# A change to a kernel

A Trainium2 kernel in raw Bass. Each change is traced through the code before it is run; then its result is given, and at the end why.

## The inputs

From the reference program:

~~~python
D_MODEL = 1024
BATCH = 1
SEQ = 256
DEPTH = 2
CHUNK = 64
N_MIXERS = 2
RMS_EPS = 1e-6
SWA_WINDOW = 128
SWA_CHUNKS = SWA_WINDOW // CHUNK
A_HEADS = 16
A_KV_HEADS = 4
A_GROUP = A_HEADS // A_KV_HEADS
A_HEAD_DIM = 64
A_Q_DIM = A_HEADS * A_HEAD_DIM
A_KV_DIM = A_KV_HEADS * A_HEAD_DIM
A_QKV_DIM = A_Q_DIM + 2 * A_KV_DIM
B_QK_HEADS = 8
B_V_HEADS = 16
B_HEAD_DIM = 128
B_QK_DIM = B_QK_HEADS * B_HEAD_DIM
B_V_DIM = B_V_HEADS * B_HEAD_DIM
B_CONV_DIM = 2 * B_QK_DIM + B_V_DIM
B_IN_DIM = B_CONV_DIM + B_V_DIM + 2 * B_V_HEADS
CONV_WIDTH = 4
D_FF_DENSE = 2816
N_EXPERTS = 8
TOP_K = 2
D_FF_EXPERT = 3584
kernel_name = 'hybrid_swa_sink_gdn_moe_trunk'
_drawn_inputs = setup_inputs
def setup_inputs(seed: int = 0) -> dict:
    key = jax.random.key(seed)
    ks = jax.random.split(key, 24)
    n_a = (DEPTH + 1) // 2
    n_b = DEPTH // 2
    f32 = jnp.float32
    def w(k, shape, fan_in):
        return jax.random.normal(k, shape, f32) * (fan_in ** -0.5)
    dt = jnp.exp(jax.random.uniform(ks[9], (n_b, B_V_HEADS), f32, np.log(1e-3), np.log(1e-1)))
    return {
        'x': jax.random.normal(ks[0], (BATCH, SEQ, D_MODEL), f32),
        'norm_g': 1.0 + 0.02 * jax.random.normal(ks[1], (DEPTH, 2, D_MODEL), f32),
        'final_norm_g': 1.0 + 0.02 * jax.random.normal(ks[2], (D_MODEL,), f32),
        'attn_w_qkv': w(ks[3], (n_a, D_MODEL, A_QKV_DIM), D_MODEL),
        'attn_b_qkv': 0.02 * jax.random.normal(ks[4], (n_a, A_QKV_DIM), f32),
        'attn_sinks': 0.5 * jax.random.normal(ks[5], (n_a, A_HEADS), f32),
        'attn_w_o': w(ks[6], (n_a, A_Q_DIM, D_MODEL), A_Q_DIM),
        'dn_w_in': w(ks[7], (n_b, D_MODEL, B_IN_DIM), D_MODEL),
        'dn_conv_w': w(ks[8], (n_b, CONV_WIDTH, B_CONV_DIM), CONV_WIDTH),
        'dn_a_log': jnp.log(jax.random.uniform(ks[10], (n_b, B_V_HEADS), f32, 1.0, 16.0)),
        'dn_dt_bias': dt + jnp.log(-jnp.expm1(-dt)),
        'dn_norm_g': 1.0 + 0.02 * jax.random.normal(ks[11], (n_b, B_HEAD_DIM), f32),
        'dn_w_o': w(ks[12], (n_b, B_V_DIM, D_MODEL), B_V_DIM),
        'ffn_w_gate': w(ks[13], (n_a, D_MODEL, D_FF_DENSE), D_MODEL),
        'ffn_w_up': w(ks[14], (n_a, D_MODEL, D_FF_DENSE), D_MODEL),
        'ffn_w_down': w(ks[15], (n_a, D_FF_DENSE, D_MODEL), D_FF_DENSE),
        'moe_w_router': w(ks[16], (n_b, D_MODEL, N_EXPERTS), D_MODEL),
        'moe_w_gate': w(ks[17], (n_b, N_EXPERTS, D_MODEL, D_FF_EXPERT), D_MODEL),
        'moe_w_up': w(ks[18], (n_b, N_EXPERTS, D_MODEL, D_FF_EXPERT), D_MODEL),
        'moe_w_down': w(ks[19], (n_b, N_EXPERTS, D_FF_EXPERT, D_MODEL), D_FF_EXPERT),
    }
def setup_inputs(seed=0):
    import zlib
    import numpy as np
    out = dict(_drawn_inputs(seed))
    spreads = {}
    factors = {}
    for name, (base, spread) in spreads.items():
        noise = np.random.default_rng([zlib.crc32(name.encode()), seed]).standard_normal(out[name].shape)
        drawn = base * np.exp(spread * noise) if base else spread * noise
        out[name] = jnp.asarray(drawn.astype(out[name].dtype))
    for name, factor in factors.items():
        out[name] = (out[name] * factor).astype(out[name].dtype)
    return out
~~~

## The kernel

This version passes the check below. Parts that the changes do not touch are left out, as marked.

~~~python
from contextlib import ExitStack
import numpy as np
import concourse.bass as bass
from concourse import mybir
ALU = mybir.AluOpType
ACT = mybir.ActivationFunctionType
F32 = mybir.dt.float32
F32R = mybir.dt.float32r
I32 = mybir.dt.int32
U32 = mybir.dt.uint32
AX_X = mybir.AxisListType.X
P = 128
SEQ = 256
TB = SEQ // P
# ... lines 15 to 23 left out
QK_DIM, V_DIM, BH = 1024, 2048, 128
# ... lines 25 to 29 left out
NE = 8
FFE = 3584
ECH = 4
TILE, TILES = 32, 3
SLOTS = TILE * TILES
PASSES = -(-SEQ // SLOTS)
TURNS = PASSES * NE
BIG = 1e30
PANEL = 2048
# ... lines 39 to 41 left out
def table():
# ... lines 43 to 52 left out
    parts["iota32"] = j % TILE + 0 * i
    parts["dump"] = np.where(j < TILES, 4 * (2 * SEQ + TILE * j + i % TILE), 0) + i // TILE
# ... lines 55 to 60 left out
def alibi():
    slope = np.exp2(-8.0 * np.arange(1, HEADS + 1, dtype=np.float32) / HEADS)
    dist = np.abs(np.arange(CHUNK)[:, None] + CHUNK - np.arange(2 * CHUNK)[None, :]).astype(np.float32)
    a = -(slope.reshape(PAIRS, 2, 1, 1) * dist).transpose(1, 2, 0, 3).reshape(P, PAIRS, 2 * CHUNK)
    first = a.copy()
    first[:, :, :CHUNK] = -BIG
    return np.ascontiguousarray(np.stack([first, a]).astype(np.float32).reshape(2, P, PAIRS * P))
def trunk(nc, x, norm_g, final_norm_g, w_qkv, b_qkv, sinks, w_o, w_in, conv_w, a_log, dt_bias, dn_norm_g,
          dn_w_o, f_gate, f_up, f_down, w_router, e_gate, e_up, e_down, tab, ali, out):
    sems = {}
# ... lines 71 to 76 stand in the diff
        return nc.alloc_sbuf_tensor_at(name, [parts, n], dt, offset=base + int(kb * KB))
    raw = at("raw", RAW * PANEL, 0)
    whi = at("whi", SPLIT * PANEL, 48, F32R)
    wlo = at("wlo", SPLIT * PANEL, 72, F32R)
    ring = [at(f"ring{n}", PANEL, kb) for n, kb in enumerate((96, 104, 24, 32, 40, 0, 8, 16, 48, 72, 56, 80, 64, 88))]
    xhi = at("xhi", 2048, 96, F32R)
    xlo = at("xlo", 2048, 104, F32R)
    X = at("X", TB * D, 112)[:, :].rearrange("p (b d) -> p b d", b=TB)
    tabs = at("tabs", 10 * P, 120)
    par = at("par", 964, 128)
    S = at("S", GH * BH, 131.875)[:, :].rearrange("p (h d) -> p h d", h=GH)
# ... lines 88 to 129 left out
    sel32 = at("sel32", TB * P, W0 + 21)[:, :].rearrange("p (b s) -> p b s", b=TB)
    picked = at("picked", D, W0 + 16)
    rowcol = at("rowcol", 4, W0 + 30.125)
    next_rows = at("next_rows", 2 * TILES, W0 + 30.25, I32)
    gather_rows = next_rows[:, TILES:2 * TILES]
    scatter_rows = at("scatter_rows", TILES, W0 + 30.3125, I32)
    dest = at("dest", TB * TURNS, W0 + 30.5)[:, :].rearrange("p (b e) -> p b e", b=TB)
    tilerow = at("tilerow", TB * TURNS * 2 * TILES, W0 + 30.75)[:, :].rearrange("p (b e t) -> p b e t", b=TB, t=2 * TILES)
    over1, over2, pos32 = (at(n_, TB * (TURNS + 1), W0 + kb)[:, :].rearrange("p (b e) -> p b e", b=TB)
                           for n_, kb in (("over1", 32), ("over2", 32.25), ("pos32", 32.5)))
# ... lines 140 to 142 left out
    xg = xg_rows[:, :].rearrange("p (t k s) -> p t k s", t=TILES, k=KT)
    ylast = at("ylast", TILES * 256, W0 + 26)
    yrow = at("yrow", TILES * 256, W0 + 33)
    zeros = at("zeros", D, W0 + 0)
    chosen = at("chosen", 2 * TB * D, W0 + 0)[:, :].rearrange("p (k b d) -> p k b d", k=2, b=TB)
    esil = at("esil", TILES * 512, W0 + 36)[:, :].rearrange("p (t c) -> p t c", t=TILES)
    ehid = at("ehid", TILES * 256, W0 + 57)
    ehT = [at(f"ehT{n}", TILES * 256, W0 + 60 + 3 * n) for n in range(2)]
    selr = at("selr", TB * TILES * P, W0 + 54)[:, :].rearrange("p (b t s) -> p b t s", b=TB, t=TILES)
    selTr = at("selTr", TB * TILES * P, W0 + 66)
    late = at("late", 2 * P, W0 + 70)
    iota32, dump = late[:, 0:P], late[:, P:P + 2 * TILES]
# ... lines 155 to 176 left out
    pos = small(TB * (TURNS + 1)).rearrange("p (b e) -> p b e", b=TB)
# ... lines 178 to 183 left out
    own, earlier = ranks[:, 0:3 * NE], ranks[:, 3 * NE:6 * NE]
# ... lines 185 to 192 left out
    with ExitStack() as ctx:
        def sem(name):
            if name not in sems:
                sems[name] = ctx.enter_context(nc.semaphore(name))
            return sems[name]
# ... lines 198 to 203 left out
        def wide(w, n0):
            for half in range(2):
                panels.append((w[half * 512:half * 512 + 512, n0:n0 + 512].rearrange("(k p) n -> p k n", p=P), 4))
        def narrow(w, n0):
            panels.append((w[:, n0:n0 + 256].rearrange("(k p) n -> p k n", p=P), 8))
# ... lines 209 to 211 left out
        for n0 in QKV_COLS:
            wide(w_qkv, n0)
# ... lines 214 to 226 left out
        def project_panel(g, m):
# ... lines 228 to 230 left out
            else:
                n0, half = 2 * QK_DIM + m // 4 * V_DIM + g * 512, m % 2
                panels.append((w_in[half * 512:half * 512 + 512, n0:n0 + 512].rearrange("(k p) n -> p k n", p=P), 4))
# ... lines 234 to 248 left out
        P_MOE = len(panels)
        EP = FFE // 256 * 3
        assert EP % RING == 0 and P_MOE % RAW == 3 and P_MOE % SPLIT == 0
        HEAD = 8
        B_MOE = P_MOE + HEAD
        AHEAD_OF_LOOP = RING - HEAD
        dense_landed = [16 * len(range(n, P_MOE, RAW)) for n in range(RAW)] + list(LANDED_ONCE)
        def expert_slot(n):
            return ring[(n - P_MOE) % RING]
        def expert_landed(n, done):
            r = n - P_MOE
            return landed[r % RING], done * (16 * EP // RING) + (dense_landed[r % RING] + 16 * (r // RING + 1))
# ... lines 261 to 264 left out
        class Split:
            def __init__(self, one):
                self.one, self.n = one, 0
            def upto(self, n):
                while self.n <= min(n, P_MOE - 1):
                    self.one(self.n, self.n)
                    self.n += 1
        def last_turn(engine):
            again = engine.value_load(npass[0:1, 0:1], min_val=0, max_val=PASSES - 1)
            return again * NE + (NE - 1)
        FILLED = ((2, 3, 4, 5, 6, 7, 7, 8, 9, 10, 11, 12, 12, 12), (2, 3, 4, 5, 6, 8, 9, 10, 11, 12, 13, 14, 15, 16),
# ... lines 276 to 282 stand in the diff
            return t.rearrange("p n (g two c) -> p n g two c", two=2, c=1 << lv)[:, :, :, odd, :]
        def conv_src(t):
            return bank[(4, 5, 2, 3)[t // 2]][:, t % 2 * SEQ:(t % 2 + 1) * SEQ]
        def tap(g, t, w):
            tile = (2 * g + t) if t < 2 else (8 + 2 * g + t - 2) if t < 4 else (16 + 4 * g + t - 4)
            return convw_v[:, w, tile:tile + 1]
        def group_part(g):
            return oall[g % 2]
# ... lines 291 to 299 left out
        def _(sp):
# ... lines 301 to 306 left out
            def panel(n, src, free):
                if free is not None:
                    sp.wait_ge(lo_ready, free)
                k = src.shape[1]
                if n == 0:
                    sp.dma_start(raw[:, 0:PANEL // 2].rearrange("p (k n) -> p k n", k=2), src[:, 0:2, :])\
                        .then_inc(first_half_landed, 16)
                    sp.dma_start(raw[:, PANEL // 2:PANEL].rearrange("p (k n) -> p k n", k=2), src[:, 2:4, :])\
                        .then_inc(landed[0], 16)
                    return
                sp.dma_start(slot(raw, n, RAW).rearrange("p (k n) -> p k n", k=k), src).then_inc(landed[n % RAW], 16)
            def upto(n0, n1):
                for n in range(n0, n1):
# ... lines 320 to 331 left out
            sp.wait_ge(sem("x_ready"), 2)
# ... lines 333 to 335 left out
            upto(P_FFN + 3, P_MOE)
# ... lines 337 to 339 left out
            def expert_panel(n, src):
                sp.dma_start(expert_slot(n)[:, :].rearrange("p (k n) -> p k n", k=src.shape[1]), src)\
                    .then_inc(landed[(n - P_MOE) % RING], 16)
            def in_rows(w, e, c, i):
                n, width = (4, 512) if c == ECH - 1 else (2, 1024)
                s_ = w[bass.ds(e, 1), :, c * 1024:c * 1024 + width].rearrange("a (p k) n -> p (a k) n", k=KT)
                return s_[:, n * i:n * i + n, :]
            down_rows = e_down.rearrange("e r n -> (e r) n")
            def head():
                for i in range(RING):
                    if i < 2:
                        sp.wait_ge(panel_used, PROJ[GROUPS - 1, 5] + 1)
                    elif i < 8:
                        sp.wait_ge(lo_ready, P_MOE - 6 + i - 2 + 1)
                    else:
                        sp.wait_ge(panel_used, P_MOE - 3 + (i - 8) // 2 + 1)
                    expert_panel(P_MOE + i, in_rows((e_gate, e_up)[i % 2], 0, i // 8, i % 8 // 2))
            def body(e, it, following):
                def panel_of(i, src):
                    sp.wait_ge(panel_used, it * EP + (B_MOE + i - RING + 1))
                    expert_panel(B_MOE + i, src)
                def gate_up(c, e_, at_, first, end):
                    for j in range(first, end):
                        panel_of(at_ + j, in_rows((e_gate, e_up)[j % 2], e_, c, j // 2))
                def down(c, at_):
                    n = 4 if c == ECH - 1 else 8
                    s_ = down_rows[bass.ds(e * FFE + c * 1024, n * P), :].rearrange("(p k) n -> p k n", k=n)
                    for i in range(n // 2):
                        panel_of(at_ + i, s_[:, 2 * i:2 * i + 2, :])
                gate_up(1, e, G1, AHEAD_OF_LOOP, 8)
                down(0, D0)
                gate_up(2, e, G2, 0, 8)
                down(1, D1)
                gate_up(3, e, G3, 0, 4)
                down(2, D2)
                if following is not None:
                    gate_up(0, following, GN, 0, 8)
                    down(3, D3)
                    gate_up(1, following, EP + G1, 0, AHEAD_OF_LOOP)
                else:
                    down(3, D3_LAST)
# ... lines 381 to 383 left out
            with sp.Fori(0, final) as it:
                e, following = sp.snap(it % NE), sp.snap((it + 1) % NE)
                body(e, it, following)
            body(NE - 1, final, None)
# ... lines 388 to 394 left out
        def _(pool):
            pool.memset(halfneg, -0.5).then_inc(sem("pool_const"), 1)
            pool.wait_ge(sem("pool_const"), 1)
            def rsqrt(dst, src, n, asked, count, scale):
                pool.wait_ge(sem(asked), count)
                pool.tensor_scalar(src, src, scale, EPS, ALU.mult, ALU.add).then_inc(sem("mean_ready"), 1)
                powers[0] += 1
                pool.wait_ge(sem("mean_ready"), powers[0])
                pool.tensor_tensor(dst, src, halfneg[:, 0:n], ALU.pow).then_inc(sem("rs_ready"), 1)
# ... lines 404 to 418 left out
            pool.wait_ge(sem("x_ready"), 2)
# ... lines 420 to 427 left out
            def scaled(g, src0, dst, fac):
                for b in range(TB):
# ... lines 430 to 432 left out
                    d_ = dst[:, 4 * b:4 * b + 4, :].rearrange("p (k r) f -> p k r f", r=2)
# ... lines 434 to 471 left out
            def body(it, last):
                pool.wait_ge(sem("yrow_ready"), it + 1)
                pool.wait_ge(sem("scatter_rows_ready"), it + 1)
                pool.wait_ge(sem("pool_const"), it * 2 + 2)
                pool.tensor_tensor(rowcol[:, 3:4], halfneg[:, 0:1], halfneg[:, 1:2], ALU.mult).then_inc(sem("pool_const"), 1)
                for t in range(TILES):
                    pool.indirect_dma_start(y_rows.rearrange("r (q c) -> (r q) c", q=4),
                                            bass.IndirectOffsetOnAxis(ap=scatter_rows[:, t:t + 1].bitcast(U32), axis=0),
                                            yrow[:, t * 256:(t + 1) * 256], None).then_inc(sem("y_stored"), 16)
                if not last:
                    pool.wait_ge(sem("numbers_read"), it + 2)
                    pool.wait_ge(sem("pool_const"), it * 2 + 3)
                    pool.tensor_tensor(rowcol[:, 3:4], halfneg[:, 0:1], halfneg[:, 1:2], ALU.mult).then_inc(sem("pool_const"), 1)
                    for t in range(TILES):
                        pool.indirect_dma_start(picked[:, t * 256:(t + 1) * 256], None, h2_rows.rearrange("r (q c) -> (r q) c", q=4),
                                                bass.IndirectOffsetOnAxis(ap=gather_rows[:, t:t + 1].bitcast(U32), axis=0))\
                            .then_inc(sem("rows_gathered"), 16)
            pool.wait_ge(sem("npass_ready"), 1)
            final = last_turn(pool)
            with pool.Fori(0, final) as it:
                body(it, False)
            body(final, True)
# ... lines 494 to 499 left out
        def _(act):
# ... lines 501 to 505 left out
            def hi(n, v):
# ... lines 507 to 509 left out
                if v == 0:
                    act.copy(whi[:, PANEL // 2:PANEL], raw[:, PANEL // 2:PANEL]).then_inc(hi_ready, 1)
                    return
                act.copy(slot(whi, n, SPLIT), slot(raw, n, RAW)).then_inc(hi_ready, 1)
# ... lines 514 to 530 left out
            act.copy(whi[:, 0:PANEL // 2], raw[:, 0:PANEL // 2]).then_inc(sem("first_half_hi"), 1)
# ... lines 532 to 537 left out
            act.copy(vsh[HD:P, 0, :], qkv[0:HD, 0, QKV - 256:])
            act.copy(vsh[0:HD, 1, :], qkv[HD:P, 0, QKV - 256:])
            act.copy(vsh[HD:P, 1, :], qkv[0:HD, 1, QKV - 256:]).then_inc(sem("vsh_ready"), 1)
            hi_panels.upto(4)
            def heads_sb(f0, f1, step):
                for f in range(f0, f1, step):
                    act.wait_ge(sem("head_psum"), f + 1)
                    act.copy(head_dst(f), head_src(f)).then_inc(sem("head_sb"), 1)
# ... lines 546 to 558 left out
            def probs_T(n):
# ... lines 560 to 562 left out
                for h in range(2):
                    i = act.copy(pT[:, 4 * h:4 * h + 4, :], bank[h].rearrange("p (j c) -> p j c", j=4))
                i.then_inc(sem("pT_ready"), 1)
            def attended_hi(n):
                act.wait_ge(sem("oT_psum"), n + 1)
                o_ = bank[2 + n % 2].rearrange("p (j t) -> p j t", j=PAIRS)
                act.copy(xhi[:, :].rearrange("p (j t) -> p j t", j=PAIRS)[:, :, n * CHUNK:(n + 1) * CHUNK], o_)\
# ... lines 570 to 587 left out
            for c in range(FCH + 1):
                if c < FCH:
# ... lines 590 to 592 left out
                    for b in range(TB):
                        i = act.activation(sil[:, b * 256:b * 256 + 256], bank[b][:, 0:256], ACT.Silu, scale=rs[:, b:b + 1])
# ... lines 595 to 597 left out
                    act.copy(hhi[:, :], bank[2]).then_inc(sem("hhi_ready"), 1)
# ... lines 599 to 601 left out
            act.copy(hhi[:, 0:256], wba[:, :]).then_inc(sem("wba_hi"), 1)
# ... lines 603 to 605 left out
            act.copy(hid[0:2 * VH, 0:SEQ], bank[4][0:2 * VH, 0:SEQ]).then_inc(sem("baT_ready"), 1)
# ... lines 607 to 616 left out
            def gate_sums():
                act.wait_ge(sem("gates_psum"), 3)
                act.activation(egc, bank[5][:, 0:32], ACT.Exp)
                act.copy(gc, bank[5][:, 0:32]).then_inc(sem("gate_act"), 1)
# ... lines 621 to 629 left out
            def outputs_hi(g):
                for f in range(2):
                    act.wait_ge(sem("on_psum"), 2 * g + f + 1)
                    act.copy(onhi[:, f * 512:(f + 1) * 512], bank[f]).then_inc(sem("onhi_ready"), 1)
# ... lines 634 to 640 left out
            for g in range(GROUPS):
# ... lines 642 to 649 left out
                act.activation(group_part(g), group_part(g), ACT.Silu).then_inc(sem("z_ready"), 1)
# ... lines 651 to 655 left out
                act.activation(cvall[:, 0:4, :], cvall[:, 0:4, :], ACT.Silu).then_inc(sem("convs_ready"), 1)
# ... lines 657 to 661 left out
                for b in range(TB):
                    i = act.copy(qk[:, 4 * b:4 * b + 4, :], four(4 + b))
                i.then_inc(sem("qk_ready"), 1)
                act.wait_ge(sem("conv_ready"), 2 * g + 2)
                act.activation(cvall[:, 4:8, :], cvall[:, 4:8, :], ACT.Silu).then_inc(sem("convs_ready"), 1)
# ... lines 667 to 672 left out
                for b in range(TB):
                    i = act.copy(qkT[:, 4 * b:4 * b + 4, :], four(b))
                i.then_inc(sem("qkT_ready"), 1)
                act.wait_ge(sem("qdT_psum"), g + 1)
                for b in range(TB):
                    i = act.copy(qdecT[:, 4 * b:4 * b + 4, :], four(4 + b))
                i.then_inc(sem("qdT_ready"), 1)
                ahead(2)
                for lv in range(1, LEVELS):
                    u = g * (LEVELS - 1) + lv - 1
                    if lv < LEVELS - 1:
                        for q in range(2):
                            act.wait_ge(*((sem("TT_ready"), 4 * (u - 1) + 2 * q + 2) if lv > 1 else (sem("TT0_ready"), 2 * g + 2)))
                            for b in range(TB):
                                n_ = slice(4 * b + 2 * q, 4 * b + 2 * q + 2)
                                i = act.copy(of_blocks(Ec[:, n_, :], lv, None), of_blocks(TT[:, n_, :], lv, 0))
                            i.then_inc(sem("Ec_ready"), 1)
                    for q in range(2):
                        act.wait_ge(sem("T_psum"), 2 * u + q + 1)
                        act.copy(Tc[:, 2 * q:2 * q + 2, :], bank[q][:, 0:256].rearrange("p (h f) -> p h f", h=2))\
# ... lines 693 to 697 left out
                for b in range(TB):
                    i = act.copy(wT[:, 4 * b:4 * b + 4, :], four(4 + b))
                i.then_inc(sem("wT_ready"), 1)
                for b in range(TB):
                    act.wait_ge(sem("v_psum"), g * TB + b + 1)
                    act.copy(vnew, bank[2].rearrange("p (h d) -> p h d", h=GH)).then_inc(sem("v_ready"), 1)
# ... lines 704 to 707 left out
                    i.then_inc(sem("sq_ready"), 1)
                    if b == 0:
                        ahead(9)
            outputs_hi(GROUPS - 1)
            hi_panels.upto(P_MOE - 1)
            for j in range(4):
                act.wait_ge(sem("hT_psum"), 13 + j)
                act.copy(hTf[:, 2 * j:2 * j + 2, :], bank[j].rearrange("p (k t) -> p k t", k=2)).then_inc(sem("hTf_ready"), 1)
# ... lines 716 to 725 stand in the diff
                    act.copy(picked[:, h * 512:(h + 1) * 512], bank[6 + h]).then_inc(sem("picked_ready"), 1)
            def gathered_sb():
                for h in range(2):
                    act.wait_ge(sem("gath_psum"), h + 1)
                    rows_ = bank[6 + h].rearrange("p (k s) -> p k s", k=4)[:, :, 0:SLOTS]
                    act.copy(xg[:, :, 4 * h:4 * h + 4, :].rearrange("p t k i -> p k t i"),
# ... lines 732 to 743 stand in the diff
                    act.copy(selTr[:, 0:512], bank[6])
                    act.copy(selTr[:, 512:768], bank[7][:, 0:256]).then_inc(sem("selT_ready"), 1)
                silu(used(G2 + 8), True)
                silu(used(G3 + 4), False)
                if last:
                    return
                silu(used(GN + 8), True)
            act.wait_ge(sem("route_dve"), 1)
# ... lines 752 to 758 stand in the diff
                body(it, False)
            body(final, True)
            output_row(final * EP + (P_MOE + EP), ylast, "ylast_ready")
            act.wait_ge(sem("last_added"), 4)
            act.activation(squares[:, 0, :], X[:, 0, :], ACT.Square, accum_out=ms[:, 0:1]).then_inc(sem("last_square_ready"), 1)
        @block.vector
        def _(dve):
            chain = [0]
# ... lines 767 to 770 left out
            def lo(n, v):
                if v == 0:
                    h_ = slice(0, PANEL // 2)
                    dve.wait_ge(sem("first_half_hi"), 1)
                    dve.tensor_tensor(wlo[:, h_], raw[:, h_], whi[:, h_].bitcast(F32), ALU.subtract)\
                        .then_inc(sem("first_half_lo"), 1)
                    h_ = slice(PANEL // 2, PANEL)
                    dve.wait_ge(hi_ready, 1)
                    dve.tensor_tensor(wlo[:, h_], raw[:, h_], whi[:, h_].bitcast(F32), ALU.subtract).then_inc(lo_ready, 1)
# ... lines 780 to 793 left out
            def add_y(used, nth):
                for h in range(2):
                    dve.wait_ge(*((panel_used, used) if h else (sem("half_rows"), nth)))
# ... lines 797 to 799 left out
                    i.then_inc(sem("x_ready"), 1)
# ... lines 801 to 935 left out
            def add_outputs(g, h, first_bank):
                dve.wait_ge(panel_used, WO[g, h] + 1)
                for b in range(TB):
                    s_ = X[:, b, h * 512:(h + 1) * 512]
                    i = dve.tensor_tensor(s_, s_, bank[first_bank(b, h)], ALU.add)
# ... lines 941 to 1045 left out
                    dve.wait_ge(sem("zg_ready"), g + 1)
                    dve.tensor_tensor(z_, z_, otmp[b][:, :], ALU.mult).then_inc(sem("o_done"), 1)
                    if b == 0:
                        ahead(9)
            outputs_lo(GROUPS - 1)
            lo_panels.upto(P_MOE - 1)
            for h in range(2):
                add_outputs(GROUPS - 1, h, lambda b, h: 4 + 2 * b + h).then_inc(sem("x_ready"), 1)
            dve.wait_ge(sem("x_ready"), 6)
            for b in range(TB):
# ... lines 1056 to 1062 stand in the diff
            for b in range(TB):
                dve.scalar_tensor_tensor(out=H3[:, b, :], in0=X[:, b, :], scalar=rs[:, b:b + 1], in1=gain3[:, :],
                                         op0=ALU.mult, op1=ALU.mult).then_inc(sem("h2_ready"), 1)
# ... lines 1066 to 1072 stand in the diff
                dve.wait_ge(sem("esil_ready"), u + 1)
                if earlier_:
# ... lines 1075 to 1081 stand in the diff
            def select(turn):
                for b in range(TB):
                    i = dve.tensor_scalar(sel[:, b, :], tb_("iota"), pos[:, b, bass.ds(turn, 1)], None, ALU.is_equal)
                return i
            def select32(turn):
                for b in range(TB):
                    i = dve.tensor_scalar(sel32[:, b, :], iota32, pos32[:, b, bass.ds(turn, 1)], None, ALU.is_equal)
                return i
            def select_last(turn):
                for b in range(TB):
                    for t in range(TILES):
                        i = dve.tensor_scalar(selr[:, b, t, :], iota32, float(TILE * t), pos[:, b, bass.ds(turn, 1)],
# ... lines 1094 to 1102 left out
            def body(it, last):
                if last:
                    select_last(it)
                hidden(it * ECH + 1, False, True)
                if not last:
                    dve.wait_ge(sem("numbers_read"), it + 1)
                    select32(it + 1).then_inc(sem("sel_ready"), 1)
                hidden(it * ECH + 2, True, True)
                if not last:
# ... lines 1112 to 1118 stand in the diff
                    for t in range(TILES):
                        i = dve.transpose(xg[:, t, :, :], picked[:, t * 256:(t + 1) * 256].rearrange("p (j k) -> p k j", k=KT))
                    i.then_inc(sem("xg_ready"), 2)
                if last:
# ... lines 1123 to 1131 stand in the diff
            for b in range(TB):
                i = dve.tensor_copy(lg[:, b * NE:(b + 1) * NE], bank[6 + b][:, 0:NE])
            link(i)
            topu = topi.bitcast(U32)
            for b in range(TB):
                i = dve.max(top[:, b * NE:(b + 1) * NE], lg[:, b * NE:(b + 1) * NE])
            link(i)
            for b in range(TB):
                i = dve.max_index(topu[:, b * NE:(b + 1) * NE], top[:, b * NE:(b + 1) * NE], lg[:, b * NE:(b + 1) * NE])
# ... lines 1141 to 1164 left out
            dve.tensor_scalar(pos[:, :, TURNS:], pos[:, :, 0:1], -float(PASSES * SLOTS), None, ALU.add)
# ... lines 1166 to 1171 left out
            dve.tensor_scalar(over1, pos, TILE - 0.5, 1.0, ALU.is_gt, ALU.mult)
            link(dve.tensor_scalar(over2, pos, 2 * TILE - 0.5, 1.0, ALU.is_gt, ALU.mult))
            link(dve.scalar_tensor_tensor(out=pos32, in0=over1, scalar=-float(TILE), in1=pos, op0=ALU.mult, op1=ALU.add))
            link(dve.scalar_tensor_tensor(out=pos32, in0=over2, scalar=-float(TILE), in1=pos32, op0=ALU.mult, op1=ALU.add))
# ... lines 1176 to 1186 left out
            link(dve.scalar_tensor_tensor(out=dest, in0=dest, scalar=-2.0 * SEQ, in1=pos[:, :, 0:TURNS],
                                          op0=ALU.add, op1=ALU.subtract))
            lists = ((0, dest), (TILES, rowcol[:, 0:TB].unsqueeze(2).broadcast_to([P, TB, TURNS])))
            for t, rows_ in lists:
                dve.tensor_tensor(tilerow[:, :, :, t + 1], rows_, over1[:, :, 0:TURNS], ALU.mult)
                i = dve.tensor_tensor(tilerow[:, :, :, t + 2], rows_, over2[:, :, 0:TURNS], ALU.mult)
            link(i)
            for t, rows_ in lists:
                i = dve.tensor_tensor(tilerow[:, :, :, t], rows_, tilerow[:, :, :, t + 1], ALU.subtract)
            link(i)
            for t, rows_ in lists:
                i = dve.tensor_tensor(tilerow[:, :, :, t + 1], tilerow[:, :, :, t + 1], tilerow[:, :, :, t + 2], ALU.subtract)
            link(i)
            link(dve.tensor_copy(scatter_rows[:, :], dump[:, 0:TILES]))
# ... lines 1201 to 1203 left out
            link(dve.reciprocal(gt[:, 0:2], gt[:, 0:2]))
            link(dve.tensor_tensor(gt[:, 2:4], gt[:, 0:2], e2[:, 0:2], ALU.mult))
            for b in range(TB):
                e_ = slice(b * NE + NE - 1, b * NE + NE)
                i = dve.tensor_scalar(cmb[:, b:b + 1], oh1[:, e_], gt[:, b:b + 1], None, ALU.mult)
            link(i)
            for b in range(TB):
                e_ = slice(b * NE + NE - 1, b * NE + NE)
# ... lines 1212 to 1219 stand in the diff
                body(it, False)
            body(final, True)
            for b in range(TB):
                for q in range(4):
                    dve.wait_ge(sem("last_comb_psum"), 4 * b + q + 1)
                    s_ = X[:, b, q * 256:(q + 1) * 256]
                    dve.scalar_tensor_tensor(out=s_, in0=bank[LAST_BANKS[4 * b + q]][:, 0:256], scalar=cmb[:, b:b + 1], in1=s_,
                                             op0=ALU.mult, op1=ALU.add).then_inc(sem("last_added"), 1)
# ... lines 1228 to 1237 left out
        def _(pe):
# ... lines 1239 to 1278 left out
            def row_half(n, b, lhs, first, last):
                use(n)
                for k in range(2):
                    for h in range(2):
                        i = triple(bank[4 + 2 * b + h], *lhs(k, b), n, slice(k * 1024 + h * 512, k * 1024 + (h + 1) * 512),
                                   first and k == 0, last and k == 1)
# ... lines 1285 to 1294 left out
            def row_panel(n, lhs, first, last):
                for b in range(TB):
                    i = row_half(n, b, lhs, first, last)
                i.then_inc(panel_used, 1)
                return n + 1
            def transposed(h_, norm):
                for j in range(4):
# ... lines 1302 to 1304 left out
                        pe.wait_ge(sem("x_ready"), 2 * (norm - 1) + j // 2 + 1)
                    for kk in range(2):
                        for b in range(TB):
                            k = 2 * j + kk
                            i = pe.transpose(bank[j][:, kk * SEQ + b * P:kk * SEQ + (b + 1) * P],
                                             h_[:, b, k * P:(k + 1) * P], ident)
                    i.then_inc(sem("hT_psum"), 1)
            def keep_clock(count, o_):
                for _ in range(count):
# ... lines 1314 to 1342 left out
            def scores(n_, j0, j1):
                if n_ >= 2:
                    pe.wait_ge(sem("score_sb"), n_ - 1)
                for j in range(j0, j1):
                    o_ = bank[6 - 2 * (n_ % 2) + j // 4][:, j % 4 * P:(j % 4 + 1) * P]
                    i = pe.matmul(o_, qT[:, n_, 2 * j:2 * j + 2, :].rearrange("p h q -> p (h q)"),
                                  kT[:, j // 2, n_ * CHUNK:n_ * CHUNK + P], start=True, stop=True)
# ... lines 1350 to 1503 left out
            for g in range(GROUPS):
                done = [0]
                def filling(place):
                    for k in range(done[0], FILLED[g][place]):
# ... lines 1508 to 1515 left out
                    done[0] = max(done[0], FILLED[g][place])
                for half in range(2):
                    pe.wait_ge(sem(("prj_qk_ready", "prj_v_ready")[half]), g + 1)
                    for t in range(4 * half, 4 * half + 4):
                        src = (group_part(g), prj_v)[half]
                        for b in range(TB):
                            i = pe.transpose(conv_src(t)[:, b * P:(b + 1) * P], src[:, b, t % 4 * P:(t % 4 + 1) * P], ident)
# ... lines 1523 to 1651 left out
                    i = pe.matmul(bank[6 + b][:, 0:NE], hTf[:, k, b * P:(b + 1) * P], wr[:, k * NE:(k + 1) * NE],
                                  start=k == 0, stop=k == KT - 1)
            i.then_inc(sem("gates_psum"), 1)
            keep_clock(13, bank[1])
            pe.wait_ge(sem("masks_ready"), 1)
            pe.matmul(bank[0][:, 0:3 * NE], tb_("tri"), own, start=True, stop=False)
            pe.matmul(bank[0][:, 0:3 * NE], tb_("ones"), earlier, start=False, stop=True).then_inc(sem("gates_psum"), 1)
            keep_clock(8, bank[1])
            pe.wait_ge(sem("h2lo_ready"), TB)
# ... lines 1661 to 1667 stand in the diff
                    for n in (n0 + 2 * i, n0 + 2 * i + 1):
                        pe.wait_ge(*expert_landed(n, done))
                        w.append(expert_slot(n)[:, :].rearrange("p (k s h c) -> p k s h c", k=k_, s=2, h=2))
                    for k in range(k_):
# ... lines 1672 to 1678 stand in the diff
            def down(n0, done, u, even, m0, m1, wide_, first, last):
                pe.wait_ge(sem("ehT_ready"), u + 1)
                eT = ehT[0 if even else 1]
                for m in range(m0, m1):
                    n = n0 + m
                    pe.wait_ge(*expert_landed(n, done))
                    w = expert_slot(n)
                    for k in range(2):
                        for t in range(TILES):
# ... lines 1688 to 1701 stand in the diff
                pe.wait_ge(sem("sel_ready"), tokens + 1)
                for h in range(2):
                    s_ = slice(h * 512, (h + 1) * 512)
                    for b in range(TB):
                        pe.matmul(bank[6 + h], sel[:, b, :], h2hi[:, b, s_], start=b == 0, stop=False)
                        i = pe.matmul(bank[6 + h], sel[:, b, :], h2lo[:, b, s_], start=False, stop=b == TB - 1)
                    i.then_inc(sem("pick_psum"), 1)
            def gather():
                by_block = picked[:, :].rearrange("p (r k) -> p k r", k=KT)
                for h in range(2):
                    pe.wait_ge(sem("picked_ready"), 2)
# ... lines 1713 to 1720 stand in the diff
                if last:
                    pe.wait_ge(sem("selr_ready"), 1)
                    for t in range(TILES):
                        for b in range(TB):
                            k = t * TB + b
                            i = pe.transpose(bank[6 + k // 4][:, k % 4 * P:(k % 4 + 1) * P], selr[:, b, t, :], ident)
                    i.then_inc(sem("selT_psum"), 1)
                down(B_MOE + D0, it, it * ECH, True, 3, 4, True, False, False)
                if last:
                    pe.wait_ge(sem("selT_ready"), 1)
                hidden_done(it * ECH + 1)
                gate_up(B_MOE + G2, it, 0, 8)
# ... lines 1733 to 1739 stand in the diff
                hidden_done(it * ECH + 2)
                gate_up(B_MOE + G3, it, 0, 4, False)
                down(B_MOE + D2, it, it * ECH + 2, True, 0, 4, True, False, False)
                if not last:
                    pe.wait_ge(sem("xg_ready"), it * 2 + 4)
                hidden_done(it * ECH + 3)
                if not last:
                    gate_up(B_MOE + GN, it, 0, 8)
                down(B_MOE + (D3_LAST if last else D3), it, it * ECH + 3, False, 0, 2, False, False, True)
            pe.wait_ge(sem("zeroed"), 1)
            pick(0)
            keep_clock(4, bank[1])
# ... lines 1752 to 1766 stand in the diff
            pe.wait_ge(sem("ylast_ready"), 1)
            for b in range(TB):
                for q in range(4):
                    p_ = slice(TILE * q, TILE * (q + 1))
                    for t in range(TILES):
                        i = pe.matmul(bank[LAST_BANKS[4 * b + q]][:, 0:256], selTr[p_, (t * TB + b) * P:(t * TB + b + 1) * P],
                                      ylast[p_, t * 256:(t + 1) * 256], start=t == 0, stop=t == TILES - 1)
                    i.then_inc(sem("last_comb_psum"), 1)
# ... lines 1775 to 1796 left out
~~~

## The check

Each version is built for the chip and then run in the instruction-level simulator with its race detector on. The run must end, and the outputs must be finite and agree with the reference within bounds. A version can fail by a data race, a semaphore race, a deadlock, NaN or inf, wrong values, a read of memory that it has not written, or a refusal by the build. The simulator fills memory that was never written with NaN and refuses most reads of bytes that still belong to an earlier tile. The race detector takes semaphore waits and drains, with what follows from them, as order. Queue order serves between TensorE's matmuls and transposes, except in the row-tile case below; on another engine it does not order a compute instruction's write after an earlier compute instruction's read, whatever the distance. It also counts as data races, when nothing orders them, two engines on one PSUM bank and 32-partition quadrant, reads included; two matmuls from different row tiles of one tiling mode into one bank and quadrant; and two Pool instructions in which different Q7 cores both read or both write the same 16 partitions, the cores being counted from each operand's start partition. A wait on an engine's compute instruction covers its earlier compute instructions. Most reads of SBUF or PSUM bytes last written under another tensor's name are refused, padding included.

## Change 1, to the kernel above

~~~diff
--- before.py
+++ after.py
@@ -71,6 +71,7 @@
     psum = nc.alloc_psum_tensor("banks", [P, 8 * 512], F32)
     bank = [psum[:, n * 512:(n + 1) * 512] for n in range(8)]
     products = psum[:, 0:TILES * 512].rearrange("p (t c) -> p t c", t=TILES)
+    first_products = psum[:, 5 * 512:(5 + TILES) * 512].rearrange("p (t c) -> p t c", t=TILES)
     base = (nc.sbuf_base + 63) // 64 * 64
     KB = 1024
     def at(name, n, kb, dt=F32, parts=P):
@@ -276,7 +277,7 @@
                   (2, 3, 4, 5, 6, 8, 9, 10, 11, 12, 13, 14, 15, 16), (0, 0, 1, 2, 3, 4, 4, 4, 4, 4, 4, 4, 4, 4))
         AHEAD = ((4, 5, 6, 6, 7, 7, 8, 8, 9, 9), (4, 5, 6, 7, 8, 8, 9, 9, 10, 11), (4, 5, 6, 7, 8, 8, 9, 9, 10, 11),
                  (3, 3, 4, 4, 4, 4, 4, 4, 4, 4))
-        LAST_BANKS = (6, 7, 0, 1, 2, 3, 4, 5)
+        LAST_BANKS = (6, 7, 5, 0, 1, 2, 3, 4)
         def of_blocks(t, lv, odd):
             if odd is None:
                 return t.rearrange("p n (g c) -> p n g c", c=1 << lv)
@@ -716,10 +717,10 @@
             for b in range(TB):
                 act.wait_ge(sem("h2_ready"), b + 1)
                 act.copy(h2hi[:, b, :], H3[:, b, :]).then_inc(sem("h2hi_ready"), 1)
-            def silu(used, wide_):
+            def silu(used, wide_, src=products):
                 n_ = 512 if wide_ else 256
                 act.wait_ge(panel_used, used)
-                act.activation(esil[64:P, :, 0:n_], products[0:64, :, 0:n_], ACT.Silu).then_inc(sem("esil_ready"), 1)
+                act.activation(esil[64:P, :, 0:n_], src[0:64, :, 0:n_], ACT.Silu).then_inc(sem("esil_ready"), 1)
             def picked_rows(done):
                 for h in range(2):
                     act.wait_ge(sem("pick_psum"), done + (h + 1))
@@ -732,12 +733,13 @@
                              rows_.rearrange("p k (t i) -> p k t i", t=TILES)).then_inc(sem("xg_ready"), 1)
             def output_row(used, dst, name):
                 act.wait_ge(panel_used, used)
-                act.copy(dst[:, 0:512], bank[4])
-                act.copy(dst[:, 512:768], bank[5][:, 0:256]).then_inc(sem(name), 1)
+                act.copy(dst[:, 0:512], bank[3])
+                act.copy(dst[:, 512:768], bank[4][:, 0:256]).then_inc(sem(name), 1)
             def body(it, last):
                 def used(i):
                     return it * EP + (B_MOE + i)
                 output_row(used(0), yrow, "yrow_ready")
+                act.wait_ge(sem("ehid_ready"), it * ECH + 1)
                 silu(used(G1 + 8), True)
                 if last:
                     act.wait_ge(sem("selT_psum"), 1)
@@ -752,7 +754,7 @@
             act.activation(e2[:, 0:2], e2[:, 0:2], ACT.Exp).then_inc(sem("route_act"), 1)
             picked_rows(0)
             gathered_sb()
-            silu(P_MOE + 8, True)
+            silu(P_MOE + 8, True, first_products)
             act.wait_ge(sem("npass_ready"), 1)
             final = last_turn(act)
             with act.Fori(0, final) as it:
@@ -1056,7 +1058,7 @@
                 i = dve.tensor_tensor_reduce(H3[:, b, :], X[:, b, :], X[:, b, :], 1.0, 0.0, ALU.mult, ALU.add, ms[:, b:b + 1])
             i.then_inc(sem("ms_ready"), 1)
             for h in range(2):
-                i = dve.memset(bank[4 + h], 0.0)
+                i = dve.memset(bank[3 + h], 0.0)
             i.then_inc(sem("zeroed"), 1)
             dve.wait_ge(gain_loaded, 16)
             dve.wait_ge(sem("rs_ready"), 4 + 3 * GROUPS)
@@ -1066,7 +1068,7 @@
             def h2_low(b):
                 dve.wait_ge(sem("h2hi_ready"), b + 1)
                 dve.tensor_tensor(h2lo[:, b, :], H3[:, b, :], h2hi[:, b, :].bitcast(F32), ALU.subtract).then_inc(sem("h2lo_ready"), 1)
-            def hidden(u, even, wide_, earlier_=True):
+            def hidden(u, even, wide_, earlier_=True, src=products):
                 k_, n_ = (8, 512) if wide_ else (4, 256)
                 by_row = lambda t, s: t[64:P, :, s * n_ // 2:(s + 1) * n_ // 2].rearrange("p t (j k) -> p t k j", k=k_)
                 eT = ehT[0 if even else 1]
@@ -1075,7 +1077,7 @@
                     dve.wait_ge(sem("ehT_ready"), u)
                 for s in range(2):
                     i = dve.tensor_tensor(ehid[64 * s:64 * s + 64, 0:TILES * n_ // 2].rearrange("p (t k j) -> p t k j", t=TILES, k=k_),
-                                          by_row(products, s), by_row(esil, s), ALU.mult)
+                                          by_row(src, s), by_row(esil, s), ALU.mult)
                 i.then_inc(sem("ehid_ready"), 1)
                 dve.wait_ge(sem("ehid_ready"), u + 1)
                 dve.transpose(eT[:, 0:TILES * n_ // 2], ehid[:, 0:TILES * n_ // 2]).then_inc(sem("ehT_ready"), 1)
@@ -1112,7 +1114,7 @@
                     dve.wait_ge(sem("y_stored"), it * 48 + 112)
                     dve.tensor_copy(scatter_rows[:, :], next_rows[:, 0:TILES]).then_inc(sem("scatter_rows_ready"), 1)
                     dve.wait_ge(sem("scatter_rows_ready"), it + 2)
-                    next_turn_rows(it + 1, it + 2).then_inc(sem("numbers_read"), 1)
+                    next_turn_rows(it + 1, it + 2, bank[6]).then_inc(sem("numbers_read"), 1)
                 hidden(it * ECH + 3, False, False)
                 if not last:
                     dve.wait_ge(sem("rows_gathered"), it * 16 * TILES + 16 * TILES + 16)
@@ -1123,9 +1125,9 @@
                     add_chosen()
                     return
                 hidden(it * ECH + 4, True, True)
-            def next_turn_rows(turn, count):
+            def next_turn_rows(turn, count, numbers):
                 dve.wait_ge(sem("numbers_psum"), count)
-                e_ = bank[6][:, 0:TURNS * 2 * TILES].rearrange("p (e t) -> p e t", t=2 * TILES)[:, bass.ds(turn, 1), :]
+                e_ = numbers[:, 0:TURNS * 2 * TILES].rearrange("p (e t) -> p e t", t=2 * TILES)[:, bass.ds(turn, 1), :]
                 return dve.scalar_tensor_tensor(out=next_rows[:, :].unsqueeze(1), in0=e_, scalar=4.0, in1=dump.unsqueeze(1),
                                                 op0=ALU.mult, op1=ALU.add)
             dve.wait_ge(sem("gates_psum"), 4)
@@ -1212,8 +1214,8 @@
                 i = dve.scalar_tensor_tensor(out=cmb[:, b:b + 1], in0=oh2[:, e_], scalar=gt[:, 2 + b:3 + b], in1=cmb[:, b:b + 1],
                                              op0=ALU.mult, op1=ALU.add)
             link(i)
-            next_turn_rows(0, 1).then_inc(sem("numbers_read"), 1)
-            hidden(0, True, True, False)
+            next_turn_rows(0, 1, bank[0]).then_inc(sem("numbers_read"), 1)
+            hidden(0, True, True, False, first_products)
             dve.wait_ge(sem("npass_ready"), 1)
             final = last_turn(dve)
             with dve.Fori(0, final) as it:
@@ -1661,7 +1663,7 @@
             def token_tile(first, t, q, width):
                 at_ = t * width
                 return bank[first + at_ // 512][TILE * q:TILE * (q + 1), at_ % 512:at_ % 512 + width]
-            def gate_up(n0, done, first, end, wide_=True):
+            def gate_up(n0, done, first, end, wide_=True, first_bank=0):
                 k_, n_ = (2, 512) if wide_ else (4, 256)
                 for i in range(first // 2, end // 2):
                     w = []
@@ -1672,7 +1674,7 @@
                         kt = k_ * i + k
                         for t in range(TILES):
                             for q in range(4):
-                                last = pe.matmul(bank[t][TILE * q:TILE * (q + 1), 0:n_].rearrange("p (s c) -> p s c", s=2),
+                                last = pe.matmul(bank[first_bank + t][TILE * q:TILE * (q + 1), 0:n_].rearrange("p (s c) -> p s c", s=2),
                                                  xg[:, t, kt, :], w[q // 2][:, k, :, q % 2, :],
                                                  start=kt == 0, stop=kt == KT - 1)
                     last.then_inc(panel_used, 2)
@@ -1688,14 +1690,14 @@
                             h_ = (t * (8 if wide_ else 4) + 2 * m + k) * TILE
                             for q in range(4):
                                 at_ = k * 1024 + q * 256
-                                i = pe.matmul(token_tile(4, t, q, 256), eT[:, h_:h_ + TILE], w[:, at_:at_ + 256],
+                                i = pe.matmul(token_tile(3, t, q, 256), eT[:, h_:h_ + TILE], w[:, at_:at_ + 256],
                                               start=first and m == 0 and k == 0 and t % 2 == 0, stop=last and m == m1 - 1 and k == 1, skip_group_check=t % 2 == 1)
                     i.then_inc(panel_used, 1)
             def hidden_done(u):
                 pe.wait_ge(sem("ehid_ready"), u + 1)
-            def row_numbers():
-                for b in range(TB):
-                    i = pe.matmul(bank[6][:, 0:TURNS * 2 * TILES], sel32[:, b, :], tilerow[:, b, :, :].rearrange("p e t -> p (e t)"),
+            def row_numbers(numbers):
+                for b in range(TB):
+                    i = pe.matmul(numbers[:, 0:TURNS * 2 * TILES], sel32[:, b, :], tilerow[:, b, :, :].rearrange("p e t -> p (e t)"),
                                   start=b == 0, stop=b == TB - 1)
                 i.then_inc(sem("numbers_psum"), 1)
             def pick(tokens):
@@ -1713,8 +1715,9 @@
                     for k in range(4):
                         i = pe.transpose(bank[6 + h][:, k * P:(k + 1) * P], by_block[:, 4 * h + k], ident)
                     i.then_inc(sem("gath_psum"), 1)
-            def body(it, last):
-                hidden_done(it * ECH)
+            def body(it, last, first=False):
+                if not first:
+                    hidden_done(it * ECH)
                 gate_up(B_MOE + G1, it, 0, 8)
                 pe.wait_ge(sem("yrow_ready"), it + 1)
                 down(B_MOE + D0, it, it * ECH, True, 0, 3, True, True, False)
@@ -1733,7 +1736,7 @@
                 pe.wait_ge(sem("ehT_ready"), it * ECH + 2)
                 if not last:
                     pe.wait_ge(sem("sel_ready"), it + 2)
-                    row_numbers()
+                    row_numbers(bank[6])
                 down(B_MOE + D1, it, it * ECH + 1, False, 0, 4, True, False, False)
                 if not last:
                     pe.wait_ge(sem("numbers_read"), it + 2)
@@ -1752,15 +1755,15 @@
             gather()
             keep_clock(6, bank[1])
             pe.wait_ge(sem("xg_ready"), 2)
-            gate_up(P_MOE, 0, 0, 4)
+            gate_up(P_MOE, 0, 0, 4, True, 5)
             pe.wait_ge(sem("scatter_rows_ready"), 1)
-            row_numbers()
-            gate_up(P_MOE, 0, 4, 8)
+            row_numbers(bank[0])
+            gate_up(P_MOE, 0, 4, 8, True, 5)
             pe.wait_ge(sem("numbers_read"), 1)
             pe.wait_ge(sem("npass_ready"), 1)
             final = last_turn(pe)
             for it in range(NE - 2):
-                body(it, False)
+                body(it, False, it == 0)
             with pe.Fori(NE - 2, final) as it:
                 body(it, False)
             body(final, True)
~~~

### Trace

1. Hunks in order.
 - `first_products`: an alias of PSUM banks 5 to 7.
 - `LAST_BANKS`: becomes (6, 7, 5, 0, 1, 2, 3, 4), used by the last combine.
 - ACT `silu` gains `src`, default `products` (banks 0 to 2).
 - `output_row` reads banks 3 and 4 in place of 4 and 5; ACT `body` waits on `ehid_ready` at `it * ECH + 1` before its first `silu`.
 - The prologue `silu` reads `first_products`.
 - DVE `memset` moves from banks 4, 5 to banks 3, 4, then increments `zeroed`.
 - `hidden` gains `src`; `next_turn_rows` gains `numbers` (bank 6 in the loop, bank 0 in the prologue); `hidden(0)` reads banks 5 to 7.
 - PE `gate_up` gains `first_bank`; `down` accumulates from bank 3; `row_numbers` takes a bank; `body` skips its first `hidden_done` when `first`.
 - Prologue `gate_up` writes banks 5 to 7, and `row_numbers(bank[0])` sits between its halves.

2. First panel products in banks 5, 6, 7. Does anything still hold them? `pick(0)` and `gather()` use banks 6 and 7. ACT's `gathered_sb` reads both and increments `xg_ready` twice; PE has `pe.wait_ge(sem("xg_ready"), 2)` before `gate_up(P_MOE, 0, 0, 4, True, 5)`. Router logits in banks 6 and 7 are copied by DVE before the masks, which PE awaits through `masks_ready`. Bank 5 was the last output projection, read by `add_outputs`; PE passes `zeroed`, a later DVE instruction, before writing it. These accesses are ordered.

3. `row_numbers(bank[0])`. Bank 0 earlier held the rank matmul with `own` and `earlier`. DVE's routing chain reads it and later signals `scatter_rows_ready`, which PE awaits. The width is TURNS*2*TILES = 3*8*6 = 144 fp32 columns, inside one bank. Body 0 writes bank 0 by `gate_up(B_MOE + G1, ...)`, after `pe.wait_ge(sem("numbers_read"), 1)`, so the DVE read is finished. PE's interleaving of bank 0 with banks 5 to 7 leaves the accumulation groups apart, because `first_mm` clears only its own bank.

4. Skipped `hidden_done(0)` in trip 0. Are banks 0 to 2 free while `hidden(0)` runs? It reads banks 5 to 7, so G1 writes elsewhere. The next PE user of bank 6 in trip 0 is `row_numbers(bank[6])`, after `ehT_ready` at 2. `hidden(0)` ends with the increment of `ehT_ready` to 1, so value 2 covers it. In trip 1, `first` is False and `hidden_done(4)` waits for `ehid_ready` 5, which `hidden(4)` gives after reading banks 0 to 2.

5. `esil` reuse. With G1 able to finish early, ACT's second `silu` could overwrite `esil` while `hidden(0)` reads it. The added wait is `ehid_ready` at 1 in trip 0, 5 in trip 1, and 4*it+1 in general; that increment is on the multiply in `hidden(it * ECH)`. Can it deadlock? `hidden(0)` needs `esil_ready` 1, given by the prologue `silu`, which precedes the body on ACT. The cycle does not exist.

6. Output accumulators at banks 3, 4. `token_tile(3, t, q, 256)`: t=0 is bank 3 columns 0 to 255, t=1 bank 3 columns 256 to 511, t=2 bank 4 columns 0 to 255. `start` is set for t=0 and t=2 only, so each bank and quadrant is cleared once and t=1 overwrites. ACT copies `bank[3]` whole and half of bank 4, matching. PE holds the next `down` on `yrow_ready` at `it + 1`. First trip: yrow comes from the zeroed banks, which is why the memset exists.

7. `LAST_BANKS`. Index 0 to 7 maps once to each bank. PE waits `ylast_ready` before the combine, so banks 3 and 4 have been copied. Banks 6 and 7 held the transposed selectors, copied before `selT_ready`, which PE waits on. Bank 5 had `hidden(0)` as its last reader, long past. Banks 0 to 2 were read by the last `hidden`, covered by `hidden_done(it * ECH + 3)`.

8. The moved memset. Bank 4 was already in the old pair; bank 3 is new. Who uses bank 3 at that time? On DVE, the printed run is complete: two `add_outputs(...).then_inc(sem("x_ready"), 1)`, `dve.wait_ge(sem("x_ready"), 6)`, two `tensor_tensor_reduce`, `ms_ready`, then `dve.memset(bank[3 + h], 0.0)`. Nothing there waits on PE or ACT after `x_ready` 6.
 On PE, `transposed(h_, norm)` writes `bank[j]` for j = 0..3, each waiting `x_ready` at `2 * (norm - 1) + j // 2 + 1`. Four increments of `hT_psum` come from each call, so the counts 13 to 16 belong to norm = 3. For j=3 the wait is 2*2+1+1 = 6. So the four transposes into bank 3 begin once `x_ready` is 6, which is the very value that releases DVE.
 On ACT, `act.wait_ge(sem("hT_psum"), 13 + j)` and `act.copy(hTf[:, 2 * j:2 * j + 2, :], bank[j]...)` read bank 3 at j=3, after `hT_psum` 16.

9. Does some line order these against the memset? `zeroed` is awaited by PE only before `pick(0)`, after the transposes and the router matmuls that read `hTf`. `hTf_ready` is not awaited by DVE before the memset; the next DVE waits, `gain_loaded` and `rs_ready`, stand after it. The increments from `add_outputs` precede both sides and order neither against the other. Lines 1302 to 1304 of `transposed` are left out, yet a wait there that covers the memset would have to be on `zeroed`, whose printed wait is later, or on a later DVE instruction. The old memset on banks 4 and 5 met only banks DVE itself had just read.

10. Consequence. PE writing, and then ACT reading, bank 3 in all four quadrants is unordered with a DVE write of the same bytes. The Trainium skill's PSUM page says any two different engines among TensorE, ScalarE and VectorE in one bank and quadrant together raise a collision. If the memset landed between transpose and copy, `hTf` blocks 6 and 7 would become zero and the routing wrong; if it landed before the transposes, the zeros for yrow would be lost. The detector needs no such timing, since it goes by semaphore order.

11. Forecast: the products' move to banks 5 to 7, the `esil` wait and the last combine hold. The unordered memset of bank 3 against the norm-3 transposes and the ACT copy is present on every schedule, and comes before the expert loop, so a data race is expected to be reported first.

Verdict before the run: it fails with a data race (chance of passing: 6 in 100).

### Result

The version failed with a data race.

~~~text
PsumBankConflict: PSUM bank conflict (core 0): PE WRITE(banks) and the earlier DVE WRITE(banks) both use PSUM bank 3, partitions 0-31, and nothing orders them: the earlier instruction is DVE instruction #573 and engine PE is only synchronized with DVE instructions through #568.
Prior Instruction I-3064 : DVE Memset out=[dt.float32@banks_set+1536:[[4096, 128], [1, 512]]] mode=Const constant=0 
Current Instruction I-7742 :  PE Matmult wait:S[x_ready]>=6 out=[dt.float32@banks_set+1536:[[4096, 128], [1, 128]]] in=[dt.float32@tabs_69_set:[[1280, 128], [1, 128]], dt.float32@X_68_set+768:[[2048, 128], [1, 128]]] start_tensor_calc=True stop_tensor_calc=True is_transpose=True tile_size=(128, 128) tile_position=(0, 0) 
~~~

## Trying a fix

Steps 8 to 10 found it: DVE Memset #573 on bank 3 and the PE transpose waiting on x_ready 6 are unordered; PE knows DVE only through #568. The memset must follow hTf's readers: gates_psum 4, the logits, supplies that, with zeroed still gating pick(0).

~~~diff
--- before.py
+++ after.py
@@ -1058,7 +1058,4 @@
                 i = dve.tensor_tensor_reduce(H3[:, b, :], X[:, b, :], X[:, b, :], 1.0, 0.0, ALU.mult, ALU.add, ms[:, b:b + 1])
             i.then_inc(sem("ms_ready"), 1)
-            for h in range(2):
-                i = dve.memset(bank[3 + h], 0.0)
-            i.then_inc(sem("zeroed"), 1)
             dve.wait_ge(gain_loaded, 16)
             dve.wait_ge(sem("rs_ready"), 4 + 3 * GROUPS)
@@ -1135,4 +1132,7 @@
                 i = dve.tensor_copy(lg[:, b * NE:(b + 1) * NE], bank[6 + b][:, 0:NE])
             link(i)
+            for h in range(2):
+                i = dve.memset(bank[3 + h], 0.0)
+            i.then_inc(sem("zeroed"), 1)
             topu = topi.bitcast(U32)
             for b in range(TB):
~~~

The logits matmuls read all of hTf, so gates_psum 4 follows both the PE transposes and the ACT copies of bank 3. PE asks for zeroed only at pick(0), and nothing printed before gates_psum 4 needs it, so no cycle arises. No semaphore count changes. The remaining risk is a left-out use of zeroed or of banks 3 and 4, or a later fault in the moved expert banks. Chance of passing: 85 in 100.

The patched version passed the check.

The run confirms that no race on bank 3 remains; it was not run on a chip. The patch cures the fault with no new wait and gives up only the memset's early place. "must follow hTf's readers" asks too much: the ACT copy at j=3 suffices, so a wait on that copy's `hTf_ready` would also do. That PE orders the logits after the `hTf` copies, and that all `k` are read, rests on left-out lines.

## Why change 1 failed

The Trainium skill's PSUM page decides the case: TensorE and VectorE may not be in one bank and quadrant at once. In the kernel before the change, banks 4 and 5 protected the memset, since DVE's own `add_outputs` had just read them and no other engine uses them again before PE's wait on `zeroed`. A run on a chip can go wrong: error 1004, or zeros over transposes before ACT copies them to `hTf`.

The trace in hindsight. The forecast was right, and by the true cause: step 8 decided it, deriving `x_ready` 6 for both sides, and step 9 found no later order.

The loss of "the zeros for yrow", which step 10 names, does not by itself show that wrong output would follow. `scatter_rows` starts as a copy of `dump`, so the first store goes to rows from 2·256 = 512 up. No run shown tests the kernel without the zeros.

Steps 2 and 3 lean on left-out routing lines for `masks_ready` and `scatter_rows_ready`. The patched version keeps banks 5 to 7, the `esil` wait, `row_numbers(bank[0])` and the new `LAST_BANKS`, so its pass settles those doubts, and steps 6 and 7 on the accumulators' banks and the last combine, for the simulator. Step 9's doubt about the left-out lines of `transposed` is settled by the message of the failing run.

To carry over. When a PSUM initialisation moves to another bank, list who writes and reads that bank around that point, and find for each access by another engine a wait that orders it before or after the memset. A semaphore count that releases both sides orders neither against the other.
